# A change to a kernel

A Trainium2 kernel in raw Bass. Each change is traced through the code before it is run; then its result is given, and at the end why.

## The inputs

From the reference program:

~~~python
D_MODEL = 1024
BATCH = 1
SEQ = 128
DEPTH = 2
DEC_BATCH = 1
DEC_SEQ = 128
PAST_LEN = 128
GRID_W = 64
N_EVEN = (DEPTH + 1) // 2
N_ODD = DEPTH // 2
N_MOD = 6
NORM_EPS = 1e-6
HY_W = D_MODEL // 2
HY_ORDER = 2
HY_SHORT = 3
HY_EMB = 33
HY_BANDS = (HY_EMB - 1) // 2
HY_FFN = 64
HY_TARGET = 1e-2
HY_FAST = 0.3
HY_SLOW = 1.5
RW_W = D_MODEL // 2
RW_N = 64
RW_H = RW_W // RW_N
RW_WLORA = 32
RW_ALORA = 32
RW_GLORA = 96
RW_LN_EPS = 64e-5
RW_PROJ = 3 * RW_W + 2 * RW_WLORA + 2 * RW_ALORA + RW_GLORA
P_EVEN = 3 * HY_W + RW_PROJ
GD_H = 8
GD_DK = 128
GD_DV = 128
GD_QK = GD_H * GD_DK
GD_W = GD_H * GD_DV
GD_CONV = 3
GD_CHUNK = 64
P_ODD = 2 * GD_QK + 2 * GD_W + 4 * GD_H
D_FF = 2816
N_EXP = 8
TOP_K = 2
E_FF = 3584
kernel_name = 'hybrid_hyena_rwkv7_gdn_diffusion_step'
~~~

## The kernel

This version passes the check below. Parts that the changes do not touch are left out, as marked.

~~~python
import math
from contextlib import ExitStack
import numpy as np
import concourse.bass as bass
from concourse import mybir
F32 = mybir.dt.float32
U8 = mybir.dt.uint8
I32 = mybir.dt.int32
ALU = mybir.AluOpType
ACT = mybir.ActivationFunctionType
AX = mybir.AxisListType
LOG_EXP = "natural_log_exp_and_others"
P = 128
T = 128
NS = 2
TT = NS * T
D = 1024
DC = D // P
HYC = 4
RWC = 4
RWN = 64
KAPPA = math.exp(-0.5)
# ... lines 23 to 29 left out
HB64 = P // 2
NMASK = 2 * LEVELS * HB64 + 6 * P + 2 * HB64
EVEN_IN_TILES = 7
# ... lines 33 to 41 left out
FIRST = {}
_n = 0
for _name, _k in STREAM:
    FIRST[_name] = _n
    _n += _k
STREAM_TILES = _n
# ... lines 48 to 78 left out
    row, col = i[:, None], i[None, :]
# ... lines 80 to 133 left out
    rr, cc = (tok // 64).astype(np.float32), (tok % 64).astype(np.float32)
# ... lines 135 to 138 left out
def program(nc, A, O):
    ctx = ExitStack()
    with ctx:
# ... lines 142 to 155 left out
            def last(self, eng, ins):
                self.n += 1
                ins.then_inc(self.sem, 1)
            def sync(self, eng):
                eng.wait_ge(self.sem, self.n)
        ps = [ctx.enter_context(nc.psum_tensor(f"bank{i}", [P, 512], F32)) for i in range(8)]
# ... lines 162 to 170 left out
        ARENA = (nc.SBUF_PARTITION_SIZE_BYTES - 16384 - 768 - 4 * (RING * TILE + DC * TT + NPARAM + NCONST[0] + 192 + 64 + TT + 256)
                 - NMASK) // 4 // 8 * 8
        arena = sb("arena", [P, ARENA])
        floats = [0]
# ... lines 175 to 185 left out
        def drop(to):
            floats[0] = to
        def pcol(name, i=0, n=None):
            o, k = PCOL[name]
            n = k - i if n is None else n
            return par[:, o + i:o + i + n]
        cons = {0: con0}
        def cc(name):
            g, o, k = CCOL[name]
            return cons[g][:, o:o + k]
        ident, ones, bones = cc("ident"), cc("ones"), cc("bones")
# ... lines 197 to 204 left out
        dve_link, act_link, pool_link = Link("dve_link"), Link("act_link"), Link("pool_link")
# ... lines 206 to 213 left out
        def feed(sp, upto, stop=STREAM_TILES):
            while feed.n < stop and BEFORE[feed.n] < upto:
                n = feed.n
                if BEFORE[n] >= 0:
                    sp.wait_ge(s_used, BEFORE[n] + 1)
                sp.dma_start(slot(n), A["stream"][SOURCE[n]]).then_inc(s_slot[SLOT[n]], 16)
                feed.n += 1
        feed.n = 0
# ... lines 222 to 302 left out
        rwp = take(14, TT)
        yT = take(DC, TT)
        m_rw = floats[0]
        hT = take(DC, TT)
        HA = take(2, 512)
        HB = take(2, 512)
        cons[1] = take(NCONST[1])
        m_hy = floats[0]
# ... lines 311 to 349 left out
        def act_ada(act, G, buf):
            used(act, ADA_TILES[2 * G + 1])
            nc.scalar.activation(buf, ada_bank(G)[:, 0:TT], ACT.Copy).then_inc(s_ada, 1)
        def pe_ada_t(pe, G, buf):
            pe.wait_ge(s_ada, G + 1)
            for t in range(2):
                mm = nc.tensor.transpose(ada_bank(G)[:, t * P:(t + 1) * P], buf[:, t * P:(t + 1) * P], ident)
            mm.then_inc(s_adat, 1)
        def dve_ada(dve, G):
            dve.wait_ge(s_adat, G + 1)
            layer, m = G // 6, 8 * (G % 6)
            nc.vector.tensor_tensor(mod[:, layer, m:m + 8, :],
                                    ada_bank(G)[:, 0:TT].rearrange("p (m r) -> p m r", r=32)[:, :, 0:NS],
                                    pcol(f"ada_b{layer}")[:, m:m + 8].unsqueeze(2).broadcast_to([P, 8, 2]), ALU.add)\
                .then_inc(s_mod, 1)
        def used(eng, n):
            eng.wait_ge(s_used, n + 1)
        def dve_scl(dve, sub):
            layer, second = divmod(sub, 2)
            dve.wait_ge(s_mod, 6 * layer + 3 * second + 2)
            g = pcol(["gmix", "gffn"][second] + str(layer)).unsqueeze(2).broadcast_to([P, DC, 2])
            m = 24 * second + 8
            dve_link(dve, nc.vector.tensor_scalar(scl[:, sub], mod[:, layer, m:m + 8, :], 1.0, None, ALU.add))
            dve_link(dve, nc.vector.tensor_tensor(scl[:, sub], scl[:, sub], g, ALU.mult))
# ... lines 374 to 388 left out
            def _(pool):
                nc.gpsimd.memset(silc[:], 0.0).then_inc(s_silc, 1)
# ... lines 391 to 438 left out
                    nc.tensor.matmul(ps[2 + o][:], cc("dft_c"), fsum[:, 0, o, :], start=True, stop=True).then_inc(s_hf, 1)
                    nc.tensor.matmul(ps[4 + o][:], cc("dft_s"), fsum[:, 1, o, :], start=True, stop=True).then_inc(s_hf, 1)
# ... lines 441 to 482 left out
        lora = arena[:, ARENA - 1024:ARENA - 512]
        s0 = arena[:, ARENA - 512:].rearrange("p (g c v) -> p g c v", g=2, c=4)
        assert floats[0] <= ARENA - 1024
        s_rwc = sem("rwkv_params_loaded")
        EC = 26
        EVEN_BANKS = [0, 1, 6, 7]
        def projected(eng, m, last, first, before=0):
# ... lines 490 to 493 left out
        with nc.Block() as block:
            @block.sync
            def _(sp):
# ... lines 497 to 503 stand in the diff
                pool.wait_ge(s_par, 48)
                nc.gpsimd.tensor_copy(masks[:], mask_f)
            @block.scalar
            def _(act):
                act.wait_ge(s_pz, 1)
                for m in range(EC):
                    projected(act, m, EC - 1, FIRST["even_in"])
                    if m >= 4:
                        act.wait_ge(s_pc, m - 3)
                    rows = 96 if m == EC - 1 else P
                    src = ps[EVEN_BANKS[m % 4]][0:rows, 0:TT].rearrange("p (s t) -> p s t", s=NS)
                    nc.scalar.activation(pad[0:rows, m % 4, :, 1:T + 1], src, ACT.Copy).then_inc(s_pad, 1)
# ... lines 516 to 565 left out
        drop(m_u)
        vt = hT.rearrange("p j t -> p (j t)").rearrange("p (g s c) -> p g s c", g=2, s=NS)
        za = take(4, 512)
        sp_ab = take(2, 512)
        adac2 = take(TT)
# ... lines 571 to 647 stand in the diff
        NTX = (LEVELS - 2, LEVELS - 1)
        blk = lambda h: slice(HB64 * h, HB64 * h + HB64)
        s_Z, s_Zs = ([sem(f"{n}{g}") for g in range(2)] for n in ("solved", "solution_copied"))
        class Inversion:
# ... lines 652 to 740 left out
            def solution_part(self, eng, r, g, k):
                rows = blk(g if k == 0 else 1 - g)
                dst = (self.H if k == 1 else self.Z)[g][rows].rearrange("p q v -> p (q v)")
                eng.wait_ge(s_Z[g], 3 * r + k + 1)
                return dst, ps[2 + g if k == 1 else g][rows, 0:4 * self.n]
            def act_solve(self, act, r):
                for k in range(3):
                    dst, src = self.solution_part(act, r, 0, k)
                    nc.scalar.activation(dst, src, ACT.Copy).then_inc(s_Zs[0], 1)
            def dve_solve(self, dve, r):
                for k in range(3):
                    dst, src = self.solution_part(dve, r, 1, k)
                    nc.vector.tensor_copy(dst, src).then_inc(s_Zs[1], 1)
            def solved(self, eng, r):
# ... lines 755 to 764 stand in the diff
            n = math.prod(shape)
            ap = spare[:, spared[0]:spared[0] + n]
            spared[0] += n
# ... lines 768 to 782 stand in the diff
        sst = s0
        y4 = yT[:, 4:8, :].rearrange("p c t -> p (c t)")
        g2 = AT[1].rearrange("p q k t -> p (q k t)")[0:96, 0:512]
        ybuf, std = take_spare(TT), take_spare(TT)
        RHS_LEVEL = 3
        s_zero = sem("scores_zeroed")
        s_kr, s_ksq, s_kss, s_krt = sem("kk_raw_ready"), sem("kk_squared"), sem("kk_sumsq_done"), sem("kk_root_done")
        s_tanh = sem("lora_tanh_done")
        s_lor, s_sg, s_Q, s_exp, s_unit = (sem("lora_done"), sem("sigmoids_done"), sem("decay_sums_ready"),
                                           sem("decays_ready"), sem("unit_ready"))
        s_gen, s_sel, s_tk, s_tks = sem("scores_done"), sem("scores_masked"), sem("tok_major_done"), sem("tok_major_copied")
        s_G, s_Gs = sem("rhs_done"), sem("rhs_copied")
        s_Y, s_Ys, s_S, s_Ss = sem("rw_out_done"), sem("rw_out_copied"), sem("rw_state_done"), sem("rw_state_copied")
        s_s0, s_bon, s_bss, s_bons = sem("s0_scaled"), sem("bonus_arg_ready"), sem("bonus_sum_done"), sem("bonus_ready")
# ... lines 797 to 809 left out
        def pe_out_proj(pe, first, src, sig, begun):
            for d in range(DC):
# ... lines 812 to 815 left out
                elif d % 2:
# ... lines 817 to 822 stand in the diff
        with nc.Block() as block:
            @block.sync
            def _(sp):
                feed(sp, FIRST["ada1"] + 12)
                sp.wait_ge(s_Y, RWC)
                sp.dma_start(g2, A["g2"]).then_inc(s_rwc, 16)
                sp.wait_ge(s_Ss, 8)
                sp.dma_start(O["srw"], sst).then_inc(s_stored, 16)
# ... lines 831 to 859 stand in the diff
                            pool.wait_ge(s_Z[g], 3 * c)
# ... lines 861 to 879 stand in the diff
                def deviation(c):
# ... lines 881 to 912 stand in the diff
                    if c:
                        act.wait_ge(s_S, 2 * c)
                    nc.scalar.activation(vtok.rearrange("p s t -> p (s t)"), ps[7][:, 256:512], ACT.Copy).then_inc(s_tks, 1)
                    for g in range(2):
                        act.wait_ge(s_tk, 3 * c + 2 + g)
                        nc.scalar.activation(bkt[g].rearrange("p a t -> p (a t)"), ps[6][:, TT:2 * TT], ACT.Copy).then_inc(s_tks, 1)
# ... lines 919 to 932 stand in the diff
                                nc.scalar.activation(Gs[g].rearrange("p q v -> p (q v)"), ps[7][:, g * TT:(g + 1) * TT], ACT.Copy)\
                                    .then_inc(s_Gs, 1)
# ... lines 935 to 941 stand in the diff
                square(RWC - 1)
# ... lines 943 to 954 stand in the diff
                    nc.tensor.matmul(ps[6][:, 0:TT], bones, yT[:, 4 + c, :], start=True, stop=True).then_inc(s_mn, 1)
# ... lines 956 to 971 stand in the diff
                        pe.wait_ge(s_Ys, c)
                        pe.wait_ge(s_bons, c)
                    else:
                        pe.wait_ge(s_sg, 4)
                    for s in range(NS):
                        mm = nc.tensor.transpose(ps[7][:, TT + s * T:TT + (s + 1) * T], rwp[:, 8 + c, s * T:(s + 1) * T], ident)
                    mm.then_inc(s_tk, 1)
                    for g in range(2):
# ... lines 980 to 982 left out
                        pe.wait_ge(s_unit, k + 1)
                        pe.wait_ge(s_sg, 4 * (c + 1))
# ... lines 985 to 989 left out
                        for s in range(NS):
                            tok = slice(s * T, (s + 1) * T)
                            for i in range(2):
                                for hh in range(2):
                                    nc.tensor.matmul(ps[2 * s + hh][:, i * TT:(i + 1) * TT].rearrange("p (a t) -> p a t", a=2),
                                                     bk[g][blk(hh), i, tok], ar[c % 2][g][blk(hh), :, tok], start=True, stop=True,
                                                     tile_position=(HB64 * hh, 0))
                        for s in range(NS):
                            for h in range(2):
                                part = slice(s * T + HB64 * h, s * T + HB64 * h + HB64)
                                for hh in range(2):
                                    mm = nc.tensor.matmul(ps[4 + hh][blk(h), s * HB64:(s + 1) * HB64], ar[c % 2][g][blk(hh), 0, part],
                                                          bk[g][blk(hh), 0, part], start=True, stop=True,
                                                          tile_position=(HB64 * hh, HB64 * h))
# ... lines 1004 to 1007 left out
                        mm.then_inc(s_tk, 1)
# ... lines 1009 to 1011 left out
                    if c < RWC - 1:
                        unit_key(c + 1)
                    pe.wait_ge(s_tks, 3 * c + 3)
                    pe.wait_ge(s_sel, 6 * (2 * c + 2))
                    up = lambda g, q, h: AT[0][blk(h), q, 0, blk(h)] if g == 0 else Ab[1][blk(h), q]
                    for l in range(1, LEVELS):
# ... lines 1018 to 1024 stand in the diff
                            mean(c - 1)
                        if l == 4 and c:
                            variance(c - 1)
                        if l == RHS_LEVEL:
                            for g in range(2):
                                if g == 0:
                                    pe.wait_ge(s_s0, 4 * c + 4)
# ... lines 1032 to 1040 left out
                    inv.pe_solve(pe, c, Gs, lambda g: pe.wait_ge(s_Gs, 2 * c + g + 1), [AT[g][:, :, 0, :] for g in range(2)])
# ... lines 1042 to 1053 left out
                    mm.then_inc(s_Y, 1)
                    for g in range(2):
                        nc.tensor.matmul(ps[2 + g][:, 0:T], bkt[g][:, 0, :], Zs[g][:, 0:2, :].rearrange("p q v -> p (q v)"),
                                         start=True, stop=False)
                        nc.tensor.matmul(ps[2 + g][:, 0:T], bkt[g][:, 1, :], vtok[:, 0, :], start=False, stop=True)\
# ... lines 1059 to 1065 stand in the diff
                pe.wait_ge(s_rwc, 48)
                for c in range(RWC):
                    mm = nc.tensor.matmul(ps[4 + c // 2][:, (c % 2) * TT:(c % 2 + 1) * TT], g2[:, c * P:(c + 1) * P],
                                          rwp[0:96, 13, :], start=True, stop=True)
                mm.then_inc(s_gg, 1)
                variance(RWC - 1)
                pe.wait_ge(s_Ss, 2 * RWC)
                pe_out_begin(pe, FIRST["even_out"], yT, 4, range(2, DC))
# ... lines 1074 to 1085 stand in the diff
                    V.scalar_tensor_tensor(y, ps[6][:, 0:TT], -1 / 64.0, y, ALU.mult, ALU.add).then_inc(s_yc, 1)
                def norm(c):
                    y = yT[:, 4 + c, :]
                    dve.wait_ge(s_std, c + 1)
# ... lines 1090 to 1130 stand in the diff
                        k = 2 * c + g
                        dve.wait_ge(s_gen, k + 1)
                        if c == 0:
                            dve.wait_ge(s_zero, 3 + 3 * g)
# ... lines 1135 to 1138 left out
                        for hh in range(2):
                            V.copy_predicated(Ab[g][:, hh:4:2, :], selc[:, g, :].unsqueeze(1).broadcast_to([P, 2, HB64]),
                                              v3(ps[4 + hh][:, 0:T])).then_inc(s_sel, 1)
                    def first(g):
                        dve.wait_ge(s_sel, 6 * (2 * c + g + 1))
                        diag = [(blk(h), AT[g][blk(h), :, 0, blk(h)]) for h in range(2)]
                        whole = [(slice(0, P), Ab[g])]
# ... lines 1146 to 1172 stand in the diff
                        dve.wait_ge(s_S, 2 * c + g + 1)
                        for hh in range(2):
                            rows = slice(64 * hh, 64 * hh + 64)
                            ins = V.tensor_scalar(sst[rows, g, c, :], ps[2 + g][rows, 64 * hh:64 * hh + 64],
                                                  eh[c % 2][g][rows, 0:1], None, ALU.mult)
                        ins.then_inc(s_Ss, 1)
                    dve.wait_ge(s_bss, c + 1)
# ... lines 1180 to 1192 left out
        def dve_residual(dve, sig, count, tile, layer, m):
            for b in range(4):
# ... lines 1195 to 1198 left out
                for d in (2 * b, 2 * b + 1):
                    for s in range(NS):
                        x = xT[:, d, s * T:(s + 1) * T]
                        ins = nc.vector.scalar_tensor_tensor(x, ps[b][:, (d % 2) * TT + s * T:(d % 2) * TT + (s + 1) * T],
# ... lines 1203 to 1214 left out
            def _(sp):
                feed(sp, FIRST["ffn"] + 17 - 4)
            @block.gpsimd
            def _(pool):
                pass
# ... lines 1220 to 1268 left out
            def _(dve):
                dve_residual(dve, s_op, 0, FIRST["even_out"] + 1, 0, 16)
                n1.dve(dve)
                for m in range(FC):
                    dve.wait_ge(s_sil, m + 1)
                    if m >= 8 and m % 4 == 0:
                        used(dve, FIRST["ffn"] + 3 * (m // 4 - 2) + 2)
                    nc.vector.tensor_tensor(act4[:, (m // 4) % 2, m % 4, :], ps[4 + m % 4][:, TT:2 * TT], sgt[:, m % 2, :],
                                            ALU.mult).then_inc(s_act, 1)
                dve_residual(dve, None, 0, FIRST["ffn"] + 16, 0, 40)
# ... lines 1279 to 1425 left out
        PAIRS = GH // 2
# ... lines 1427 to 1442 left out
        with nc.Block() as block:
# ... lines 1444 to 1549 left out
                def decays(n, g):
                    act_link.sync(act)
                    nc.scalar.activation(QK[n % 2][g], QK[n % 2][g], ACT.Exp, scale=-1.0).then_inc(s_gam, 1)
# ... lines 1553 to 1793 left out
            def _(dve):
# ... lines 1795 to 1833 left out
                def scaled_decays(n, g):
                    dve.wait_ge(s_gam, 2 * n + g + 1)
                    for hh in range(2):
                        ins = V.tensor_tensor(At[n % 2][g][:, hh:4:2], QK[n % 2][g][:, hh:4:2], row_bank(g, hh)[:, :, 1, :], ALU.mult)
                    ins.then_inc(s_sc, 1)
                def keys(n, g):
                    dve.wait_ge(s_kq, n + 1)
                    dve.wait_ge(s_sc, PARTS5 * n + DECAYS + 2)
                    for hh in range(2):
                        a = At[n % 2][g][:, hh:4:2]
                        ins = V.tensor_tensor(a, kq_bank(hh)[:, :, 1], a, ALU.mult)
                    ins.then_inc(s_sc, 1)
# ... lines 1846 to 1935 left out
        floats[0] = m_experts
# ... lines 1937 to 1947 left out
            def _(sp):
                feed(sp, STREAM_TILES)
                sp.wait_ge(s_plan, ORDER_KNOWN)
                feed_first_expert(sp, sp.value_load(order[0:1, 0:1], min_val=0, max_val=NE - 1))
            @block.gpsimd
            def _(pool):
                pass
# ... lines 1955 to 2358 left out
            def _(pool):
                pass
# ... lines 2361 to 2373 left out
            def _(pe):
                overflow = more(pe)
                with pe.If(overflow > 0):
                    pe_pass(pe, rest)
                    pe.wait_ge(rest.acc, rest.base + 4 * NE)
                    pe.wait_ge(s_again, AGAIN + 16 * XRING)
                pe_pass(pe, main)
                n4.pe(pe, ps[0], DONE)
            @block.vector
            def _(dve):
                V = nc.vector
                dve.wait_ge(s_plan, PLAN_READY)
                overflow = more(dve)
                with dve.If(overflow > 0):
                    dve_pass(dve, rest)
                    dve.wait_ge(rest.acc, rest.base + 4 * NE)
                dve_pass(dve, main)
                dve.wait_ge(main.acc, main.base + 4 * NE)
                n4.dve_final(dve, yout)
# ... lines 2393 to 2401 left out
        at = 0
# ... lines 2403 to 2449 left out
             "even_in": _in_tiles(i["e_w_in"][0], _by(3296)), "even_out": _out_tiles(i["e_w_out"][0]),
# ... lines 2451 to 2495 left out
~~~

## The check

Each version is built for the chip and then run in the instruction-level simulator with its race detector on. The run must end, and the outputs must be finite and agree with the reference within bounds. A version can fail by a data race, a semaphore race, a deadlock, NaN or inf, wrong values, a read of memory that it has not written, or a refusal by the build. The simulator fills memory that was never written with NaN and refuses most reads of bytes that still belong to an earlier tile.

## Change 1, to the kernel above

~~~diff
--- before.py
+++ after.py
@@ -497,7 +497,7 @@
                 sp.dma_start(mask_f, A["masks"]).then_inc(s_par, 16)
                 for dst, src in ((lora, A["lora"]), (s0, A["s0rw"])):
                     sp.dma_start(dst, src).then_inc(s_rwc, 16)
-                feed(sp, FIRST["even_in"] + EVEN_IN_TILES - 4)
+                feed(sp, FIRST["even_in"] + EVEN_IN_TILES - 1)
             @block.gpsimd
             def _(pool):
                 nc.gpsimd.memset(pad[:], 0.0).then_inc(s_pz, 1)
@@ -571,77 +571,7 @@
         s_tr, s_vt, s_z, s_y, s_zt = (sem("hy_transposed"), sem("hy_token_major"), sem("hy_dft_done"),
                                       sem("hy_spectrum_ready"), sem("hy_time_done"))
         s_z1 = sem("hy_gated")
-        with nc.Block() as block:
-            @block.sync
-            def _(sp):
-                feed(sp, FIRST["ada0b"] + 8 - 4)
-            @block.gpsimd
-            def _(pool):
-                pass
-            @block.scalar
-            def _(act):
-                for k in range(4):
-                    act.wait_ge(s_tr, k + 1)
-                    nc.scalar.activation(vt[:, k // 2, k % 2, :], ps[k][:], ACT.Copy).then_inc(s_vt, 1)
-                for k in range(4):
-                    act_ada(act, 2 + k, adac2)
-            @block.tensor
-            def _(pe):
-                for k in range(4):
-                    g, s = divmod(k, 2)
-                    for c in range(HYC):
-                        mm = nc.tensor.transpose(ps[k][:, c * P:(c + 1) * P], u[:, 4 * g + c, s * T:(s + 1) * T], ident)
-                    mm.then_inc(s_tr, 1)
-                for o in range(2):
-                    for s in range(NS):
-                        k = 2 * o + s
-                        if o == 0:
-                            pe.wait_ge(s_vt, s + 1)
-                        else:
-                            pe.wait_ge(s_z1, s + 1)
-                        if k >= 1:
-                            pe.wait_ge(s_y, k)
-                        if k == 0:
-                            pe.wait_ge(s_vt, 2)
-                        nc.tensor.matmul(ps[4][:], cc("dft_c"), vt[:, 0, s, :], start=True, stop=True)
-                        nc.tensor.matmul(ps[5][:], cc("dft_s"), vt[:, 0, s, :], start=True, stop=True).then_inc(s_z, 1)
-                        pe_ada(pe, 2 + k)
-                        pe.wait_ge(s_y, k + 1)
-                        if o == 0:
-                            nc.tensor.matmul(ps[s][:], cc("inv_c"), sp_ab[:, 0, :], start=True, stop=False)
-                            nc.tensor.matmul(ps[s][:], cc("inv_s"), sp_ab[:, 1, :], start=False, stop=True)\
-                                .then_inc(s_zt, 1)
-                        else:
-                            for c in range(HYC):
-                                out = ps[s][:, c * P:(c + 1) * P]
-                                nc.tensor.matmul(out, sp_ab[:, 0, c * P:(c + 1) * P], cc("inv_c"), start=True, stop=False)
-                                mm = nc.tensor.matmul(out, sp_ab[:, 1, c * P:(c + 1) * P], cc("inv_s"),
-                                                      start=False, stop=True)
-                            mm.then_inc(s_zt, 1)
-                        pe_ada_t(pe, 2 + k, adac2)
-            @block.vector
-            def _(dve):
-                for o in range(2):
-                    for s in range(NS):
-                        k = 2 * o + s
-                        dve.wait_ge(s_z, k + 1)
-                        for i, (bank, h) in enumerate(((ps[4], HA), (ps[5], HB), (ps[4], HB), (ps[5], HA))):
-                            dve_link.last(dve, nc.vector.tensor_tensor(za[:, i, :], bank[:], h[:, o, :], ALU.mult))
-                        dve_link.sync(dve)
-                        if k >= 1:
-                            dve.wait_ge(s_zt, k)
-                        dve_link(dve, nc.vector.tensor_tensor(sp_ab[:, 0, :], za[:, 0, :], za[:, 1, :], ALU.subtract))
-                        nc.vector.tensor_tensor(sp_ab[:, 1, :], za[:, 2, :], za[:, 3, :], ALU.add).then_inc(s_y, 1)
-                        dve.wait_ge(s_zt, k + 1)
-                        if o == 0:
-                            dve.wait_ge(s_vt, 4)
-                            nc.vector.tensor_tensor(vt[:, 0, s, :], ps[s][:], vt[:, 1, s, :], ALU.mult).then_inc(s_z1, 1)
-                        else:
-                            dve_link(dve, nc.vector.tensor_tensor(
-                                yT[:, 0:4, s * T:(s + 1) * T], ps[s][:].rearrange("p (c t) -> p c t", c=4),
-                                u[:, 8:12, s * T:(s + 1) * T], ALU.mult))
-                        dve_ada(dve, 2 + k)
-                dve_scl(dve, 1)
+        m_free = floats[0]
         s_id, s_T, s_U = ([sem(f"{n}{g}") for g in range(2)] for n in ("identity_set", "T_level_done", "U_level_done"))
         s_X, s_Xs, s_TX, s_XU = ([sem(f"{n}{g}") for g in range(2)] for n in ("AT_done", "AT_copied", "TAT_done", "TATt_done"))
         NT, NU = (LEVELS - 1, LEVELS), (LEVELS, LEVELS - 1)
@@ -755,10 +685,13 @@
                 for g in range(2):
                     eng.wait_ge(s_Zs[g], 3 * r)
         drop(m_rw)
-        m_keep = floats[0]
         inv = Inversion(RWN)
-        AT = [take(4, 4, T) for _ in range(2)]
-        Ab = [take(4, HB64) for _ in range(2)]
+        AT, Ab = [take(4, 4, T)], [take(4, HB64)]
+        assert floats[0] == m_hy
+        ar0, bk = ([take(2, TT) for _ in range(2)] for _ in range(2))
+        assert floats[0] == m_hy + 8 * TT
+        AT.append(take(4, 4, T))
+        Ab.append(take(4, HB64))
         spare = ring[:, SPARE, :]
         spared = [0]
         def take_spare(*shape):
@@ -768,15 +701,18 @@
             assert spared[0] <= TILE
             names = "abc"[:len(shape)]
             return ap.rearrange(f"p ({' '.join(names)}) -> p {' '.join(names)}", **{names[i]: shape[i] for i in range(len(shape))})
-        ar = [[take(2, TT) for _ in range(2)], [take_spare(2, TT) for _ in range(2)]]
-        bk = [take(2, TT) for _ in range(2)]
+        ar = [ar0, [take_spare(2, TT) for _ in range(2)]]
         bkt = [take(2, T) for _ in range(2)]
         vtok = take(NS, T)
-        Qs, Ws, sgs, avs = ([take(TT) for _ in range(2)] for _ in range(4))
-        kk, ksq, knm = take(TT), take_spare(TT), take_spare(TT)
-        bon, kd = [take(TT), take_spare(TT)], [take_spare(TT) for _ in range(2)]
+        late = [yT[:, 4 + k, :] for k in range(4)]
+        kk, ksq, knm = [late[2], take(TT)], [late[0], take_spare(TT)], [late[1], take_spare(TT)]
+        bon, kd = [take(TT), take_spare(TT)], [[late[3], late[0]], [take_spare(TT) for _ in range(2)]]
+        bonus = lambda c: bon[c % 2] if c else late[1]
         Gs, Zs = [take_spare(4, RWN) for _ in range(2)], inv.Z
         s0s = [[take(2, RWN) for _ in range(2)], [take_spare(2, RWN) for _ in range(2)]]
+        assert floats[0] <= m_free
+        drop(m_free)
+        Qs, Ws, sgs, avs = ([take(TT) for _ in range(2)] for _ in range(4))
         hp = [take(NS) for _ in range(2)]
         eh = [[take(NS) for _ in range(2)] for _ in range(2)]
         assert floats[0] <= ARENA - 1024
@@ -817,6 +753,197 @@
                     mm.then_inc(sig, 1)
         s_uk, s_kd = sem("unit_key_ready"), sem("keys_scaled")
         v3 = lambda ap: ap.rearrange("p (s t) -> p s t", s=NS)
+        def lora_bank(c, g, i):
+            return (ps[[2, 3, 6, 1][2 * g + i]] if c == 0 else ps[4 + 2 * g + i])[:, 0:TT]
+        def lora_products(pe, c):
+            for g in range(2):
+                for i in range(2):
+                    b = 64 * i + 32 * g
+                    mm = nc.tensor.matmul(lora_bank(c, g, i), lora[b:b + 32, c * P:(c + 1) * P], rwp[b:b + 32, 12, :],
+                                          start=True, stop=True, tile_position=(b, 0))
+            mm.then_inc(s_lor, 1)
+        def keys(pool, c, g):
+            kc, r, av, b = rwp[:, 4 + c, :], rwp[:, c, :], avs[g], bonus(c)
+            pool.wait_ge(s_sg, 4 * c + 2 * g + 2)
+            pool.wait_ge(s_uk, c + 1)
+            if c:
+                pool.wait_ge(s_unit, 2 * c)
+            else:
+                pool.wait_ge(s_rwc, 32)
+            pool_link(pool, nc.gpsimd.tensor_scalar(kd[c > 0][g], av, -1.0, pcol("ka", c, 1), ALU.add, ALU.mult))
+            pool_link(pool, nc.gpsimd.tensor_tensor(av, av, kk[c > 0], ALU.mult))
+            pool_link(pool, nc.gpsimd.tensor_tensor(kd[c > 0][g], kd[c > 0][g], kc, ALU.mult))
+            nc.gpsimd.tensor_tensor(kd[c > 0][g], kd[c > 0][g], kc, ALU.add).then_inc(s_kd, 1)
+            if g == 1:
+                pool.wait_ge(s_kd, 2 * c + 2)
+                if c >= 2:
+                    pool.wait_ge(s_bss, c - 1)
+                pool_link(pool, nc.gpsimd.tensor_tensor(b, kd[c > 0][0], kd[c > 0][1], ALU.add))
+                pool_link(pool, nc.gpsimd.tensor_scalar(b, b, pcol("rk", c, 1), None, ALU.mult))
+                nc.gpsimd.tensor_tensor(b, b, r, ALU.mult).then_inc(s_bon, 1)
+        def key_squares(act, c):
+            act.wait_ge(s_kr, c + 1)
+            nc.scalar.activation(ksq[c > 0], kk[c > 0], ACT.Square).then_inc(s_ksq, 1)
+        def key_norm(act, c):
+            act.wait_ge(s_kss, c + 1)
+            act_link(act, nc.scalar.activation(knm[c > 0], (ps[6] if c == 0 else ps[7])[:, 256:512], ACT.Relu, bias=cc("minus_tiny")))
+            act_link(act, nc.scalar.activation(knm[c > 0], knm[c > 0], ACT.Ln, bias=cc("tiny")))
+            nc.scalar.activation(knm[c > 0], knm[c > 0], ACT.Exp, scale=-0.5).then_inc(s_krt, 1)
+        def sigmoids(act, c):
+            act.wait_ge(s_lor, c + 1)
+            if c:
+                act.wait_ge(s_unit, 2 * c)
+            for g in range(2):
+                for i, (dst, bias) in enumerate(((sgs, "w0"), (avs, "a0"))):
+                    nc.scalar.activation(dst[g], lora_bank(c, g, i), ACT.Sigmoid, bias=pcol(bias, 4 * g + c, 1))\
+                        .then_inc(s_sg, 1)
+            nc.scalar.preload_act_table_set(LOG_EXP)
+        def decays(act, c, g):
+            act.wait_ge(s_Q, 2 * c + g + 1)
+            if c >= 2:
+                act.wait_ge(s_Y, c - 1)
+                act.wait_ge(s_Ss, 2 * (c - 1))
+            incl, excl, sign = (Qs[0], Ws[0], -KAPPA) if g == 0 else (Ws[1], Qs[1], KAPPA)
+            a = ar[c % 2][g]
+            nc.scalar.activation(a[:, 0, :], excl, ACT.Exp, scale=sign).then_inc(s_exp, 1)
+            nc.scalar.activation(a[:, 1, :], incl, ACT.Exp, scale=sign).then_inc(s_exp, 1)
+            nc.scalar.activation(sgs[g], incl, ACT.Exp, scale=-sign).then_inc(s_exp, 1)
+            nc.scalar.activation(eh[c % 2][g], hp[g], ACT.Exp, scale=-KAPPA).then_inc(s_exp, 1)
+        def raw_key(dve, c):
+            nc.vector.tensor_scalar(kk[c > 0], rwp[:, 4 + c, :], pcol("kk", c, 1), None, ALU.mult).then_inc(s_kr, 1)
+        def unit_key(dve, c):
+            dve.wait_ge(s_krt, c + 1)
+            nc.vector.tensor_tensor(kk[c > 0], kk[c > 0], knm[c > 0], ALU.mult).then_inc(s_uk, 1)
+            dve.wait_ge(s_uk, c + 1)
+        def sums(dve, c, g):
+            k = 2 * c + g
+            Q, W, sg = Qs[g], Ws[g], sgs[g]
+            dve.wait_ge(s_sg, 2 * (k + 1))
+            if c:
+                dve.wait_ge(s_exp, 4 * (k - 1))
+            dve_link(dve, nc.vector.tensor_tensor_scan(Q, cc("reset"), sg, 0.0, ALU.mult, ALU.add))
+            dve_link(dve, nc.vector.tensor_scalar(hp[g], v3(Q)[:, :, T - 1], 0.5, None, ALU.mult))
+            dve_link(dve, nc.vector.tensor_tensor(v3(Q), v3(Q), hp[g].unsqueeze(2).broadcast_to([P, NS, T]), ALU.subtract))
+            nc.vector.tensor_tensor(W, Q, sg, ALU.subtract).then_inc(s_Q, 1)
+        def unit(dve, c, g):
+            k = 2 * c + g
+            r, a = rwp[:, c, :], ar[c % 2][g]
+            dve.wait_ge(s_exp, 4 * (k + 1))
+            dve.wait_ge(s_kd, k + 1)
+            if c:
+                dve.wait_ge(s_tk, 3 * (c - 1) + 2 + g)
+            dve_link.last(dve, nc.vector.scalar_tensor_tensor(a[:, 0, :], a[:, 0, :], -1.0, kk[c > 0], ALU.mult, ALU.mult))
+            dve_link.last(dve, nc.vector.tensor_tensor(a[:, 1, :], a[:, 1, :], r, ALU.mult))
+            dve_link.last(dve, nc.vector.tensor_tensor(bk[g][:, 0, :], sgs[g], avs[g], ALU.mult))
+            nc.vector.tensor_tensor(bk[g][:, 1, :], sgs[g], kd[c > 0][g], ALU.mult).then_inc(s_unit, 1)
+        def start_state(dve, c, g):
+            e, z = eh[c % 2][g], s0s[c % 2][g]
+            if c < 2:
+                dve.wait_ge(s_zero, 1 + 3 * g if c == 0 else 7 + g)
+            if c >= 2:
+                dve.wait_ge(s_Y, c - 1)
+            for hh in range(2):
+                rows = slice(64 * hh, 64 * hh + 64)
+                nc.vector.tensor_scalar(z[rows, hh, :], s0[rows, g, c, :], e[rows, 1:2], None, ALU.mult).then_inc(s_s0, 1)
+        with nc.Block() as block:
+            @block.sync
+            def _(sp):
+                feed(sp, FIRST["ada0b"] + 8 - 4)
+            @block.gpsimd
+            def _(pool):
+                for g in range(2):
+                    keys(pool, 0, g)
+            @block.scalar
+            def _(act):
+                for k in range(4):
+                    act.wait_ge(s_tr, k + 1)
+                    nc.scalar.activation(vt[:, k // 2, k % 2, :], ps[k][:], ACT.Copy).then_inc(s_vt, 1)
+                key_squares(act, 0)
+                key_norm(act, 0)
+                nc.scalar.activation(rwp[0:64, 12, :], rwp[0:64, 12, :], ACT.Tanh).then_inc(s_tanh, 1)
+                act_ada(act, 2, adac2)
+                nc.scalar.activation(rwp[0:96, 13, :], rwp[0:96, 13, :], ACT.Sigmoid).then_inc(s_tanh, 1)
+                sigmoids(act, 0)
+                act_ada(act, 3, adac2)
+                for g in range(2):
+                    decays(act, 0, g)
+                act_ada(act, 4, adac2)
+                act_ada(act, 5, adac2)
+            @block.tensor
+            def _(pe):
+                for k in range(4):
+                    g, s = divmod(k, 2)
+                    for c in range(HYC):
+                        mm = nc.tensor.transpose(ps[k][:, c * P:(c + 1) * P], u[:, 4 * g + c, s * T:(s + 1) * T], ident)
+                    mm.then_inc(s_tr, 1)
+                for o in range(2):
+                    for s in range(NS):
+                        k = 2 * o + s
+                        if o == 0:
+                            pe.wait_ge(s_vt, s + 1)
+                        else:
+                            pe.wait_ge(s_z1, s + 1)
+                        if k >= 1:
+                            pe.wait_ge(s_y, k)
+                        if k == 0:
+                            pe.wait_ge(s_vt, 2)
+                        nc.tensor.matmul(ps[4][:], cc("dft_c"), vt[:, 0, s, :], start=True, stop=True)
+                        nc.tensor.matmul(ps[5][:], cc("dft_s"), vt[:, 0, s, :], start=True, stop=True).then_inc(s_z, 1)
+                        if k == 0:
+                            pe.wait_ge(s_ksq, 1)
+                            nc.tensor.matmul(ps[6][:, 256:512], bones, ksq[0], start=True, stop=True).then_inc(s_kss, 1)
+                        pe_ada(pe, 2 + k)
+                        if k == 0:
+                            pe.wait_ge(s_krt, 1)
+                            pe.wait_ge(s_tanh, 1)
+                            pe.wait_ge(s_rwc, 32)
+                            lora_products(pe, 0)
+                        if k == 1:
+                            pe.wait_ge(s_sg, 4)
+                        pe.wait_ge(s_y, k + 1)
+                        if o == 0:
+                            nc.tensor.matmul(ps[s][:], cc("inv_c"), sp_ab[:, 0, :], start=True, stop=False)
+                            nc.tensor.matmul(ps[s][:], cc("inv_s"), sp_ab[:, 1, :], start=False, stop=True)\
+                                .then_inc(s_zt, 1)
+                        else:
+                            for c in range(HYC):
+                                out = ps[s][:, c * P:(c + 1) * P]
+                                nc.tensor.matmul(out, sp_ab[:, 0, c * P:(c + 1) * P], cc("inv_c"), start=True, stop=False)
+                                mm = nc.tensor.matmul(out, sp_ab[:, 1, c * P:(c + 1) * P], cc("inv_s"),
+                                                      start=False, stop=True)
+                            mm.then_inc(s_zt, 1)
+                        pe_ada_t(pe, 2 + k, adac2)
+            @block.vector
+            def _(dve):
+                raw_key(dve, 0)
+                for o in range(2):
+                    for s in range(NS):
+                        k = 2 * o + s
+                        dve.wait_ge(s_z, k + 1)
+                        for i, (bank, h) in enumerate(((ps[4], HA), (ps[5], HB), (ps[4], HB), (ps[5], HA))):
+                            dve_link.last(dve, nc.vector.tensor_tensor(za[:, i, :], bank[:], h[:, o, :], ALU.mult))
+                        dve_link.sync(dve)
+                        if k >= 1:
+                            dve.wait_ge(s_zt, k)
+                        dve_link(dve, nc.vector.tensor_tensor(sp_ab[:, 0, :], za[:, 0, :], za[:, 1, :], ALU.subtract))
+                        nc.vector.tensor_tensor(sp_ab[:, 1, :], za[:, 2, :], za[:, 3, :], ALU.add).then_inc(s_y, 1)
+                        if k == 0:
+                            unit_key(dve, 0)
+                        elif k == 1:
+                            for g in range(2):
+                                sums(dve, 0, g)
+                        else:
+                            unit(dve, 0, k - 2)
+                        dve.wait_ge(s_zt, k + 1)
+                        if o == 0:
+                            dve.wait_ge(s_vt, 4)
+                            nc.vector.tensor_tensor(vt[:, 0, s, :], ps[s][:], vt[:, 1, s, :], ALU.mult).then_inc(s_z1, 1)
+                        else:
+                            dve_link(dve, nc.vector.tensor_tensor(
+                                yT[:, 0:4, s * T:(s + 1) * T], ps[s][:].rearrange("p (c t) -> p c t", c=4),
+                                u[:, 8:12, s * T:(s + 1) * T], ALU.mult))
+                        dve_ada(dve, 2 + k)
+                dve_scl(dve, 1)
         def ada_groups(c, g):
             k = {(0, 0): 0, (0, 1): 1, (1, 0): 2, (1, 1): 3, (2, 0): 4, (3, 0): 5}.get((c, g))
             return [] if k is None else [6 + k]
@@ -831,29 +958,8 @@
                 sp.wait_ge(s_stored, 16)
             @block.gpsimd
             def _(pool):
-                def keys(c, g):
-                    kc, r, av, b = rwp[:, 4 + c, :], rwp[:, c, :], avs[g], bon[c % 2]
-                    pool.wait_ge(s_sg, 4 * c + 2 * g + 2)
-                    pool.wait_ge(s_uk, c + 1)
-                    if c:
-                        pool.wait_ge(s_unit, 2 * c)
-                    else:
-                        pool.wait_ge(s_rwc, 32)
-                    pool_link(pool, nc.gpsimd.tensor_scalar(kd[g], av, -1.0, pcol("ka", c, 1), ALU.add, ALU.mult))
-                    pool_link(pool, nc.gpsimd.tensor_tensor(av, av, kk, ALU.mult))
-                    pool_link(pool, nc.gpsimd.tensor_tensor(kd[g], kd[g], kc, ALU.mult))
-                    nc.gpsimd.tensor_tensor(kd[g], kd[g], kc, ALU.add).then_inc(s_kd, 1)
-                    if g == 1:
-                        pool.wait_ge(s_kd, 2 * c + 2)
-                        if c >= 2:
-                            pool.wait_ge(s_bss, c - 1)
-                        pool_link(pool, nc.gpsimd.tensor_tensor(b, kd[0], kd[1], ALU.add))
-                        pool_link(pool, nc.gpsimd.tensor_scalar(b, b, pcol("rk", c, 1), None, ALU.mult))
-                        nc.gpsimd.tensor_tensor(b, b, r, ALU.mult).then_inc(s_bon, 1)
                 for part in (s0s[0][0], AT[0], Ab[0], s0s[0][1], AT[1], Ab[1], s0s[1][0], s0s[1][1]):
                     nc.gpsimd.memset(part, 0.0).then_inc(s_zero, 1)
-                for g in range(2):
-                    keys(0, g)
                 for c in range(RWC):
                     for g in range(2):
                         if c:
@@ -861,19 +967,9 @@
                         inv.pool_reset(pool, g)
                     for g in range(2):
                         if c < RWC - 1:
-                            keys(c + 1, g)
+                            keys(pool, c + 1, g)
             @block.scalar
             def _(act):
-                nc.scalar.activation(rwp[0:64, 12, :], rwp[0:64, 12, :], ACT.Tanh).then_inc(s_tanh, 1)
-                nc.scalar.activation(rwp[0:96, 13, :], rwp[0:96, 13, :], ACT.Sigmoid).then_inc(s_tanh, 1)
-                def key_squares(c):
-                    act.wait_ge(s_kr, c + 1)
-                    nc.scalar.activation(ksq, kk, ACT.Square).then_inc(s_ksq, 1)
-                def key_norm(c):
-                    act.wait_ge(s_kss, c + 1)
-                    act_link(act, nc.scalar.activation(knm, ps[7][:, 256:512], ACT.Relu, bias=cc("minus_tiny")))
-                    act_link(act, nc.scalar.activation(knm, knm, ACT.Ln, bias=cc("tiny")))
-                    nc.scalar.activation(knm, knm, ACT.Exp, scale=-0.5).then_inc(s_krt, 1)
                 def square(c):
                     act.wait_ge(s_yc, c + 1)
                     nc.scalar.activation(ybuf, yT[:, 4 + c, :], ACT.Square).then_inc(s_ysq, 1)
@@ -881,32 +977,6 @@
                     act.wait_ge(s_vr, c + 1)
                     act_link(act, nc.scalar.activation(std, ps[6][:, TT:2 * TT], ACT.Ln, scale=1 / 64.0, bias=cc("lneps")))
                     nc.scalar.activation(std, std, ACT.Exp, scale=-0.5).then_inc(s_std, 1)
-                def sigmoids(c):
-                    act.wait_ge(s_lor, c + 1)
-                    if c:
-                        act.wait_ge(s_unit, 2 * c)
-                    for g in range(2):
-                        for i, (dst, bias) in enumerate(((sgs, "w0"), (avs, "a0"))):
-                            nc.scalar.activation(dst[g], ps[4 + 2 * g + i][:, 0:TT], ACT.Sigmoid, bias=pcol(bias, 4 * g + c, 1))\
-                                .then_inc(s_sg, 1)
-                    nc.scalar.preload_act_table_set(LOG_EXP)
-                def decays(c, g):
-                    act.wait_ge(s_Q, 2 * c + g + 1)
-                    if c >= 2:
-                        act.wait_ge(s_Y, c - 1)
-                        act.wait_ge(s_Ss, 2 * (c - 1))
-                    incl, excl, sign = (Qs[0], Ws[0], -KAPPA) if g == 0 else (Ws[1], Qs[1], KAPPA)
-                    a = ar[c % 2][g]
-                    nc.scalar.activation(a[:, 0, :], excl, ACT.Exp, scale=sign).then_inc(s_exp, 1)
-                    nc.scalar.activation(a[:, 1, :], incl, ACT.Exp, scale=sign).then_inc(s_exp, 1)
-                    nc.scalar.activation(sgs[g], incl, ACT.Exp, scale=-sign).then_inc(s_exp, 1)
-                    nc.scalar.activation(eh[c % 2][g], hp[g], ACT.Exp, scale=-KAPPA).then_inc(s_exp, 1)
-                nc.scalar.preload_act_table_set(LOG_EXP)
-                key_squares(0)
-                key_norm(0)
-                sigmoids(0)
-                for g in range(2):
-                    decays(0, g)
                 for c in range(RWC):
                     more_keys = c < RWC - 1
                     act.wait_ge(s_tk, 3 * c + 1)
@@ -919,14 +989,14 @@
                         for G in ada_groups(c, g):
                             act_ada(act, G, adac3)
                     if more_keys:
-                        key_squares(c + 1)
-                        key_norm(c + 1)
+                        key_squares(act, c + 1)
+                        key_norm(act, c + 1)
                     for l in range(1, LEVELS):
                         inv.act_level(act, c, l)
                         if l == 1 and more_keys:
-                            sigmoids(c + 1)
+                            sigmoids(act, c + 1)
                         if l == 3 and more_keys:
-                            decays(c + 1, 0)
+                            decays(act, c + 1, 0)
                         if l == RHS_LEVEL:
                             act.wait_ge(s_G, 2 * c + 2)
                             for g in range(2):
@@ -935,7 +1005,7 @@
                         if l == 4 and c:
                             square(c - 1)
                         if l == 4 and more_keys:
-                            decays(c + 1, 1)
+                            decays(act, c + 1, 1)
                         if l == 5 and c:
                             deviation(c - 1)
                     inv.act_solve(act, c)
@@ -943,12 +1013,10 @@
                 deviation(RWC - 1)
             @block.tensor
             def _(pe):
-                pe.wait_ge(s_rwc, 32)
-                pe.wait_ge(s_tanh, 1)
                 def unit_key(c):
                     pe.wait_ge(s_ksq, c + 1)
                     pe.wait_ge(s_mod, 6 + (2 * c if c < 3 else 5))
-                    nc.tensor.matmul(ps[7][:, 256:512], bones, ksq, start=True, stop=True).then_inc(s_kss, 1)
+                    nc.tensor.matmul(ps[7][:, 256:512], bones, ksq[1], start=True, stop=True).then_inc(s_kss, 1)
                 def mean(c):
                     pe.wait_ge(s_Ys, c + 1)
                     pe.wait_ge(s_bons, c + 1)
@@ -956,16 +1024,6 @@
                 def variance(c):
                     pe.wait_ge(s_ysq, c + 1)
                     nc.tensor.matmul(ps[6][:, TT:2 * TT], bones, ybuf, start=True, stop=True).then_inc(s_vr, 1)
-                def lora_products(c):
-                    for g in range(2):
-                        for i in range(2):
-                            b = 64 * i + 32 * g
-                            mm = nc.tensor.matmul(ps[4 + 2 * g + i][:, 0:TT], lora[b:b + 32, c * P:(c + 1) * P],
-                                                  rwp[b:b + 32, 12, :], start=True, stop=True, tile_position=(b, 0))
-                    mm.then_inc(s_lor, 1)
-                unit_key(0)
-                pe.wait_ge(s_krt, 1)
-                lora_products(0)
                 for c in range(RWC):
                     if c:
                         pe.wait_ge(s_U[1], c * NU[1])
@@ -1018,7 +1076,7 @@
                         inv.pe_level(pe, c, l, up)
                         if l == 1 and c < RWC - 1:
                             pe.wait_ge(s_krt, c + 2)
-                            lora_products(c + 1)
+                            lora_products(pe, c + 1)
                         if l == 3 and c < RWC - 1:
                             pe.wait_ge(s_sg, 4 * (c + 2))
                         if l == 3 and c:
@@ -1059,7 +1117,7 @@
                             .then_inc(s_S, 1)
                     pe.wait_ge(s_bon, c + 1)
                     pe.wait_ge(s_Ys, c + 1)
-                    nc.tensor.matmul(ps[6][:, TT:2 * TT], bones, bon[c % 2], start=True, stop=True).then_inc(s_bss, 1)
+                    nc.tensor.matmul(ps[6][:, TT:2 * TT], bones, bonus(c), start=True, stop=True).then_inc(s_bss, 1)
                 pe_out_begin(pe, FIRST["even_out"], yT, 4, range(2))
                 mean(RWC - 1)
                 pe.wait_ge(s_tanh, 2)
@@ -1074,12 +1132,6 @@
             @block.vector
             def _(dve):
                 V = nc.vector
-                def raw_key(c):
-                    V.tensor_scalar(kk, rwp[:, 4 + c, :], pcol("kk", c, 1), None, ALU.mult).then_inc(s_kr, 1)
-                def unit_key(c):
-                    dve.wait_ge(s_krt, c + 1)
-                    V.tensor_tensor(kk, kk, knm, ALU.mult).then_inc(s_uk, 1)
-                    dve.wait_ge(s_uk, c + 1)
                 def centre(c):
                     y = yT[:, 4 + c, :]
                     dve.wait_ge(s_mn, c + 1)
@@ -1090,41 +1142,6 @@
                     dve_link(dve, V.tensor_tensor(y, y, std, ALU.mult))
                     dve_link(dve, V.tensor_scalar(y, y, pcol("lnw", c, 1), pcol("lnb", c, 1), ALU.mult, ALU.add))
                     dve_link.last(dve, V.tensor_tensor(y, y, rwp[:, c, :], ALU.add))
-                def sums(c, g):
-                    k = 2 * c + g
-                    Q, W, sg = Qs[g], Ws[g], sgs[g]
-                    dve.wait_ge(s_sg, 2 * (k + 1))
-                    if c:
-                        dve.wait_ge(s_exp, 4 * (k - 1))
-                    dve_link(dve, V.tensor_tensor_scan(Q, cc("reset"), sg, 0.0, ALU.mult, ALU.add))
-                    dve_link(dve, V.tensor_scalar(hp[g], v3(Q)[:, :, T - 1], 0.5, None, ALU.mult))
-                    dve_link(dve, V.tensor_tensor(v3(Q), v3(Q), hp[g].unsqueeze(2).broadcast_to([P, NS, T]), ALU.subtract))
-                    V.tensor_tensor(W, Q, sg, ALU.subtract).then_inc(s_Q, 1)
-                def unit(c, g):
-                    k = 2 * c + g
-                    r, a, e, z = rwp[:, c, :], ar[c % 2][g], eh[c % 2][g], s0s[c % 2][g]
-                    dve.wait_ge(s_exp, 4 * (k + 1))
-                    dve.wait_ge(s_kd, k + 1)
-                    if c:
-                        dve.wait_ge(s_tk, 3 * (c - 1) + 2 + g)
-                    if c < 2:
-                        dve.wait_ge(s_zero, 1 + 3 * g if c == 0 else 7 + g)
-                    dve_link.last(dve, V.scalar_tensor_tensor(a[:, 0, :], a[:, 0, :], -1.0, kk, ALU.mult, ALU.mult))
-                    dve_link.last(dve, V.tensor_tensor(a[:, 1, :], a[:, 1, :], r, ALU.mult))
-                    dve_link.last(dve, V.tensor_tensor(bk[g][:, 0, :], sgs[g], avs[g], ALU.mult))
-                    V.tensor_tensor(bk[g][:, 1, :], sgs[g], kd[g], ALU.mult).then_inc(s_unit, 1)
-                    if c >= 2:
-                        dve.wait_ge(s_Y, c - 1)
-                    for hh in range(2):
-                        rows = slice(64 * hh, 64 * hh + 64)
-                        V.tensor_scalar(z[rows, hh, :], s0[rows, g, c, :], e[rows, 1:2], None, ALU.mult).then_inc(s_s0, 1)
-                raw_key(0)
-                unit_key(0)
-                for g in range(2):
-                    sums(0, g)
-                dve.wait_ge(s_rwc, 32)
-                for g in range(2):
-                    unit(0, g)
                 for c in range(RWC):
                     r, vc = rwp[:, c, :], rwp[:, 8 + c, :]
                     def select(g):
@@ -1146,27 +1163,33 @@
                         inv.dve_first(dve, c, g, whole if g == 0 else diag)
                     if c < RWC - 1:
                         dve.wait_ge(s_unit, 2 * c + 2)
-                        raw_key(c + 1)
+                        raw_key(dve, c + 1)
                     for g in range(2):
                         select(g)
                         first(g)
                         for G in ada_groups(c, g):
                             dve_ada(dve, G)
+                    if c == 0:
+                        dve.wait_ge(s_rwc, 32)
+                        for g in range(2):
+                            start_state(dve, 0, g)
                     for l in range(1, LEVELS):
                         inv.dve_level(dve, c, l)
                         if l == 1 and c < RWC - 1:
-                            unit_key(c + 1)
+                            unit_key(dve, c + 1)
                         if l == 2 and c < RWC - 1:
-                            sums(c + 1, 0)
+                            sums(dve, c + 1, 0)
                         if l == 3 and c < RWC - 1:
-                            sums(c + 1, 1)
+                            sums(dve, c + 1, 1)
                         if l == 3 and c:
                             centre(c - 1)
                         if l == 4 and c < RWC - 1:
-                            unit(c + 1, 0)
+                            unit(dve, c + 1, 0)
+                            start_state(dve, c + 1, 0)
                     inv.dve_solve(dve, c)
                     if c < RWC - 1:
-                        unit(c + 1, 1)
+                        unit(dve, c + 1, 1)
+                        start_state(dve, c + 1, 1)
                     dve.wait_ge(s_Y, c + 1)
                     V.tensor_copy(yT[:, 4 + c, :], ps[6][:, 0:TT]).then_inc(s_Ys, 1)
                     for g in range(2):
~~~

### Trace

1. Hunks in order.
- Even_in sync feed: limit `EVEN_IN_TILES - 4` becomes `- 1` (ring slots, s_used, s_slot).
- The Hyena block moves below the RWKV definitions; `m_free` is recorded.
- AT[0], Ab[0], then `ar0` and `bk` at m_hy, then AT[1], Ab[1]; `m_keep` goes.
- kk, ksq, knm, kd and the bonus get c=0 versions in yT[:, 4:8]; Qs, Ws, sgs, avs, hp, eh go above m_free.
- Helpers take the engine; `lora_bank` uses ps[2], ps[3], ps[6], ps[1] for c=0; the c=0 key sum uses ps[6].
- The Hyena block gains c=0 work on Pool, ACT, PE and DVE.
- The RWKV block loses it; the s0 scaling becomes `start_state`; `bonus(c)` feeds the bss matmul.

2. Feed. With EVEN_IN_TILES = 7 the limit goes from FIRST+3 to FIRST+6. The largest BEFORE is FIRST+5, so the largest wait is `s_used >= FIRST+6`. The block consumes tiles up to FIRST+6, which brings s_used to FIRST+7. That wait is met inside the block.

3. Arena. Does `ar0`/`bk` overwrite live Hyena data? `assert floats[0] == m_hy + 8 * TT` places them in the eight TT rows after m_hy. The lines that allocate u are left out; the size matches u[:, 0:8], whose only readers here are the transposes (`4 * g + c`, 0..7). The later read is `u[:, 8:12]`. ACT waits s_tr 1..4 before any `decays(act, 0, g)`, and DVE writes bk after `s_exp >= 4`, itself behind those waits. AT[0], Ab[0] and inv lie below m_hy over hT, HA, HB and the DFT constants, but are first written in the next block.

4. Space. Between m_hy+2048 and m_free go AT[1] 2048, Ab[1] 256, bkt 512, vtok 256, kk[1] 256, bon[0] 256, s0s[0] 256: an end at m_hy+5888. If u is 12 rows ending at m_u, m_free is m_hy + 3072 + 2048 + 1024 + 256 = m_hy+6400. The Inversion allocation behind the equality with m_hy and the total against ARENA-1024 are left out. Spare totals do not grow. Any later use of `m_keep` is also left out.

5. Spare slot. Does c=0 touch the spare ring tile while the stream still uses it? kk[0]=late[2], ksq[0]=late[0], knm[0]=late[1], kd[0]=late[3], late[0], ar0 and bk in the arena, bonus(0)=late[1]. `c > 0` selects the spare copies only from c=1, in the RWKV block. No access.

6. Aliases in late. kd[0][1] takes over ksq[0]: Pool waits `s_uk >= 1`, which follows s_krt, which follows s_kss, the PE read. bonus(0) takes over knm[0]: its reader is unit_key on DVE, which increments s_uk. Hyena writes only yT[:, 0:4]. Later `tensor_copy(yT[:, 4 + c])` at c=1 overwrites late[1]; the PE read for bss precedes s_Y=2 on the in-order PE, and DVE has waited `s_bss >= 1`. These reuses close.

7. PSUM, k=0. The PE writes ps[6][:, 256:512] after `s_ksq >= 1`; ACT reads it; the lora matmuls wait `s_krt >= 1` before writing ps[2], ps[3], ps[6], ps[1]. ps[2] and ps[3] held transposes, read by ACT copies 3 and 4, which precede the Square in ACT's strict FIFO. At k=1 the next write of ps[1] stands behind `pe.wait_ge(s_sg, 4)`, after all four sigmoid reads. Row tiles 0, 64, 32, 96 use four different banks, so the row-tile collision in the Trainium skill's page on PSUM does not arise. ada_bank is left out; ps[7] is what the RWKV block's s_mod wait before its ps[7] write suggests.

8. Deadlock, k=0. PE: s_z=1, wait s_ksq, kss, ada(2), wait s_krt, s_tanh, `s_rwc >= 32`, lora. ACT: four copies, Square on s_kr=1 (first DVE instruction), norm, tanh, act_ada(2), s_tanh=2, sigmoids on s_lor=1. DVE: s_y=1, unit_key on s_krt=1, then s_zt=1. PE reaches zt after lora and s_y=1, neither of which needs zt. `pe_ada_t(2)` needs s_ada=3, already ahead of the sigmoids. No cycle.

9. k=1 to 3. ACT's act_ada(3) needs PE's ada(3), issued before `s_sg >= 4`, which ACT has given by then. DVE sums need s_sg 2 and 4, then give s_Q 1 and 2; ACT decays give s_exp 4 and 8 before act_ada(4). At k=2 unit(0,0) needs s_exp 4 and s_kd 1; Pool needs s_sg 2, s_uk 1, s_rwc 32. At k=3 unit(0,1) needs 8 and 2. PE meanwhile waits only on s_y and s_ada, which these do not block. adac2 is rewritten only after `used` of the next group, behind the previous transpose in PE order.

10. In-place data. sgs is overwritten by ACT's third Exp after s_Q, i.e. after `W = Q - sg`; avs is rewritten by Pool and read by DVE after s_kd; hp is linked. `reset`, `tiny` and `bones` must lie outside group 1, since the passing RWKV block uses them with group 1's space reallocated. The waits at `s_rwc >= 32` cover both DMAs.

11. RWKV block. `start_state(0, g)` waits s_zero 1 and 4, the memsets of s0s[0][0] and s0s[0][1]; s_s0 reaches 4 before DVE's levels, and PE needs 4 at level 3. For c=1 it waits 7 and 8. For c>=2 the s_Y wait travels with the write. The third s_rwc increment comes after s_Y=4, hence after DVE's wait through s_s0. kk[1] is first written by raw_key(1) behind s_unit 2. The bonus buffers: c=2 writes bon[0] behind s_bss 1, c=3 writes bon[1] behind s_bss 2.

12. Names and tables. PE keeps a local `unit_key(c)`; DVE calls the outer one with an engine; the semaphores are created before the moved block. The removed LOG_EXP preload before key_norm: the Trainium skill's ScalarE page says the compiler back end puts a load before every activation that needs one, so it could cost time at most, not values.

13. Weighing. No printed line leaves an unordered access or a cycle. The riskiest new access is ACT's Exp into ar0 over u's space, closed by `act.wait_ge(s_tr, k + 1)` through 4; next is lora in ps[1], closed by `pe.wait_ge(s_sg, 4)`. The residue is the left-out sizes behind the asserts and ada_bank. The forecast is a pass.

Verdict before the run: it passes the check (chance of passing: 85 in 100).

### Result

The version passed the check. It also gave the right result on a Trainium2 chip.

## Why change 1 passed

A near version failed with a data race:

~~~text
PsumBankConflict: PSUM bank conflict (core 0): PE WRITE(bank2) and the earlier PE WRITE(bank2) both use PSUM bank 2, partitions 0-31, and nothing orders them: the earlier instruction is PE instruction #446 and engine PE is only synchronized with PE instructions through #381. PSUM collision: two Tensor Engine matmuls from different row tiles (stationary operands at SBUF partitions 0 and 64, tiling mode 32x128) write the same PSUM bank quadrant (partitions 0-127 and 0-127) without ordering. The PE array runs different row tiles of one tiling mode concurrently; on trn2 this is NRT error 1004 (PSUM_COLLISION) at 4 or more fp32 columns per matmul and silently wrong sums at 1-2 columns.
[cut]
~~~

From that version to this one:

~~~diff
--- before.py
+++ after.py
@@ -755,5 +755,5 @@
         v3 = lambda ap: ap.rearrange("p (s t) -> p s t", s=NS)
         def lora_bank(c, g, i):
-            return ps[2 + g][:, i * TT:(i + 1) * TT] if c == 0 else ps[4 + 2 * g + i][:, 0:TT]
+            return (ps[[2, 3, 6, 1][2 * g + i]] if c == 0 else ps[4 + 2 * g + i])[:, 0:TT]
         def lora_products(pe, c):
             for g in range(2):
@@ -895,8 +895,10 @@
                         pe_ada(pe, 2 + k)
                         if k == 0:
-                            pe.wait_ge(s_vt, 4)
+                            pe.wait_ge(s_krt, 1)
                             pe.wait_ge(s_tanh, 1)
                             pe.wait_ge(s_rwc, 32)
                             lora_products(pe, 0)
+                        if k == 1:
+                            pe.wait_ge(s_sg, 4)
                         pe.wait_ge(s_y, k + 1)
                         if o == 0:
~~~

The riskiest place is the c=0 low-rank product moved into the Hyena block. `lora_products` issues four matmuls with `b = 64 * i + 32 * g` and `tile_position=(b, 0)`, so their row tiles start at 0, 64, 32 and 96. No semaphore stands between them. The rule comes from the message and from the Trainium skill's PSUM page: different row tiles of one tiling mode run concurrently and must not write one bank quadrant unordered.

The near version used `ps[2 + g][:, i * TT:(i + 1) * TT]`. For g=0, row tiles 0 and 64 both wrote bank 2, in disjoint columns of the same partitions. That is the pair of row tiles and the bank the message names. This version's `ps[[2, 3, 6, 1][2 * g + i]]` gives each of the four its own bank.

The new banks bring two reuses, each with a line. Bank 6 also holds the key sum of squares, and `pe.wait_ge(s_krt, 1)` puts ACT's read of it before the lora write. Bank 1 is written again by the k=1 inverse transform, and `pe.wait_ge(s_sg, 4)` holds that until all four sigmoids have read. Banks 1, 2 and 3 held transposes whose ACT copies precede the Square that the key sum waits for. Removing one of those waits was not run.

The trace in hindsight. The forecast was right. Step 7 decided it: four row tiles, four different banks, with the waits on `s_krt` and `s_sg` covering banks 6 and 1. One sentence of step 9 is false: at k=2 and k=3 PE waits not only on `s_y` and `s_ada` but also on `s_z1` (`pe.wait_ge(s_z1, s + 1)`). DVE gives those two counts at k=0 and k=1, so the conclusion that there is no cycle stands. Steps 3 and 4 rested on the left-out allocation of u and on the Inversion sizes behind the asserts; the pass settles that these asserts hold. Step 7's ps[7] for `ada_bank` and step 10's placing of `reset` and `tiny` were inferences from other lines; `bones` is settled by the printed code, which looks it up while `cons` holds only group 0. The pass shows no conflict in the simulator, but names neither place. The correct chip run supports the values there.

To carry over. When row-tiled matmuls move to other PSUM banks, list the row tile and bank of each one issued without a wait between them, since disjoint columns of one bank do not separate them. Then, for each new bank, find the wait that orders its previous reader and its next writer.
